# A change to a kernel

A Trainium2 kernel in raw Bass. Each change is traced through the code before it is run; then its result is given, and at the end why.

## The inputs

From the reference program:

~~~python
D_MODEL = 2048
BATCH = 1
SEQ = 256
DEPTH = 2
N_A_LAYERS = DEPTH // 2
N_B_LAYERS = DEPTH - N_A_LAYERS
SSM_WIDTH = D_MODEL // 2
SSM_GROUP = 16
SSM_GROUPS = SSM_WIDTH // SSM_GROUP
SSM_STATE = 64
DT_MIN = 0.001
DT_MAX = 0.1
N_HEADS = 16
HEAD_DIM = 128
N_KV_HEADS = 4
HEADS_PER_KV = N_HEADS // N_KV_HEADS
ATTN_WIDTH = N_HEADS * HEAD_DIM
KV_WIDTH = N_KV_HEADS * HEAD_DIM
N_BRANCH = 3
CMP_BLOCK = 32
CMP_STRIDE = 16
SEL_BLOCK = 64
N_SELECT = 16
WINDOW = 512
Q_BLOCK = 64
B_IN_WIDTH = ATTN_WIDTH * (1 + N_BRANCH) + N_BRANCH * N_HEADS
LN_EPS = 1e-5
DEEPNORM_ALPHA = (2 * DEPTH) ** 0.25
DEEPNORM_BETA = (8 * DEPTH) ** -0.25
MASK_VALUE = -1e30
FORCE_SCORE = 1e6
N_RET_HEADS = D_MODEL // (2 * HEAD_DIM)
N_NA_HEADS = D_MODEL // (2 * HEAD_DIM)
N_DIFF_HEADS = D_MODEL // (2 * HEAD_DIM)
N_X_HEADS = 4
X_HEAD_DIM = 128
N_MEM = 256
GRID_W = 64
NA_WIN_ROWS = 8
NA_WIN_COLS = 16
RET_CHUNK = 128
ATTN_BLOCK = 128
FFN_HIDDEN = -((-8 * D_MODEL) // (3 * 256)) * 256
def setup_inputs(seed=0):
    out = dict(first_inputs(seed))
    for name, value in second_inputs(seed + 1).items():
        if name != "x":
            out[name + "_2"] = value
    return out
def setup_inputs(seed=0):
    import zlib
    import numpy as np
    out = dict(_drawn_inputs(seed))
    spreads = {}
    factors = {'a_lam_re': 64.0,
     'a_lam_im': 48.056,
     'a_log_dt': 50.376,
     'a_b_re': 64.0,
     'a_b_im': 64.0,
     'a_c_re': 64.0,
     'a_c_im': 64.0,
     'a_b_glu': 8.0,
     'cmp_pos_k': 8.0,
     'cmp_pos_v': 8.0,
     'norm_xattn_g_2': 8.0,
     'norm_mem_g_2': 8.0,
     'norm_ffn_g_2': 2.766,
     'ret_out_g_2': 5.851,
     'na_q_g_2': 8.0,
     'na_k_g_2': 8.0,
     'na_rpb_2': 3.428,
     'diff_q_g_2': 7.781,
     'diff_k_g_2': 5.177,
     'lambda_k2_2': 3.317,
     'diff_out_g_2': 5.717,
     'xq_g_2': 8.0,
     'xk_g_2': 8.0}
    for name, (base, spread) in spreads.items():
        noise = np.random.default_rng([zlib.crc32(name.encode()), seed]).standard_normal(out[name].shape)
        drawn = base * np.exp(spread * noise) if base else spread * noise
        out[name] = jnp.asarray(drawn.astype(out[name].dtype))
    for name, factor in factors.items():
        out[name] = (out[name] * factor).astype(out[name].dtype)
    return out
~~~

## The kernel

This version passes the check below. Parts that the changes do not touch are left out, as marked.

~~~python
import math
from itertools import chain as join
from contextlib import ExitStack
import numpy as np
import concourse.bass as bass
from concourse import mybir
F32 = mybir.dt.float32
F32R = mybir.dt.float32r
ALU = mybir.AluOpType
ACT = mybir.ActivationFunctionType
AX_X = mybir.AxisListType.X
P = 128
D = 2048
T = 256
# ... lines 15 to 21 left out
SSM_TILES = 8
STATES = 64
GROUP = 16
NH = 16
DH = 128
# ... lines 27 to 36 left out
XH = 4
# ... lines 38 to 40 left out
DEPTH = 2
# ... lines 42 to 46 left out
ROUND = 1.5 * 2.0 ** 23
# ... lines 48 to 61 left out
        self.eng, self.sem, self.n = eng, sem, 0
    def add(self, ins):
        ins.then_inc(self.sem, 1)
        self.n += 1
    def settle(self):
        self.eng.wait_ge(self.sem, self.n)
class Dense:
    def __init__(self, plan, src, kt, cols, blocks, chunks, style, iters=1, hidden=False, joined=False):
        self.src, self.kt, self.cols, self.blocks, self.style = src, kt, cols, blocks, style
# ... lines 71 to 79 left out
    def pair(self, c):
# ... lines 81 to 93 left out
def program(nc, a, out):
    ctx = ExitStack()
    with ctx:
# ... lines 97 to 100 left out
        def sem(name):
            return ctx.enter_context(nc.semaphore(name))
# ... lines 103 to 126 left out
        mem_v = sb("mem_v", P, DEPTH, MT, XH * DH)
        score = sb("score", P, 2, 512)
        probT = sb("probT", P, 2, 512)
        ident = sb("ident", P, P)
# ... lines 131 to 133 left out
        earlier = sb("earlier", P, MT, T)
        later = causal
        time_row = earlier[:, 0, :]
        ssm = causal[:, :, :].rearrange("p m t -> p (m t)").rearrange("p (k j) -> p k j", j=32)
        cmp_mask = sb("cmp_mask", P, MT, NCMP)
        row_ok = sb("row_ok", P, MT)
        state_half = sb("state_half", P, 2)
# ... lines 141 to 144 left out
        colsA = sb("colsA", P, P)
# ... lines 146 to 173 left out
        psA = ps("psA", P, 2, 512)
        psB = ps("psB", P, 512)
        psC = ps("psC", P, 512)
        turn_banks = [psA[:, 0, :], psA[:, 1, :], psB[:, :], psC[:, :]]
        def area(at, *shape):
            n = int(np.prod(shape))
            v = arena[:, at:at + n]
            if len(shape) == 2:
                return v.rearrange("p (a b) -> p a b", a=shape[0])
            if len(shape) == 3:
                return v.rearrange("p (a b c) -> p a b c", a=shape[0], b=shape[1])
            return v
        hs = area(10752, MT, D)
# ... lines 187 to 197 stand in the diff
        ln_out = area(4608, 4, 2, T)
        kcT = area(0, KVH + 1, T)
        vcT = area(1280, KVH + 1, T)
        ksT = area(2560, KVH, T)
        kwT = area(3584, KVH, T)
        v_slc = area(4608, MT, 512)
        v_win = area(5632, MT, 512)
        qT = area(6656, NH // 2, T)
        zT = area(8704, NH // 2, T)
        gate_w = area(8704, FT, NGATE)
        gate_T = area(8704, T)[0:NGATE, :]
        oT = area(10752, NH, T)
        rqT, rkT, rgT = (area(2048 * k, H8, T) for k in range(3))
        rv = area(6144, MT, H8 * DH)
        nqT, nkT, nv = area(12288, H8, T), rkT, rv
        table = area(8192, H8, 2 * T)
        dqT, dkT = area(0, NH, T), area(4096, NH, T)
        alibi = [area(12288 + 512 * k, MT, T) for k in range(2)]
        dv = area(8192, MT, D)
        xqT = area(0, XH, T)
        silu_g, hid_f, up_left = (ffn_tmp[:, k, :, :] for k in range(3))
        A_RE, A_IM, A_DT, A_D, A_BGLU = 0, 32, 64, 96, 104
# ... lines 220 to 253 left out
            sem("scores_ready"), sem("scores_biased"), sem("max_ready"), sem("exp_ready"))
        probs_ready, probs_turned, probT_ready, o_ready, o_used = (
            sem("probs_ready"), sem("probs_turned"), sem("probT_ready"), sem("o_ready"), sem("o_used"))
# ... lines 257 to 262 stand in the diff
        phase_ready, trig_ready, bu_ready, bu_read = (
            sem("s5_phase_ready"), sem("s5_trig_ready"), sem("s5_bu_ready"), sem("s5_bu_read"))
        h_ready, y_ready, y_summed, gelu_done, glu_mixed = (
# ... lines 266 to 380 left out
        for part in (*nsa[0], *nsa[1], na, xat[0], dif, xat[1]):
# ... lines 382 to 409 left out
        for part in (norm_mem, norm_ret, norm_na, norm_x[0], norm_c, norm_do, norm_x[1]):
# ... lines 411 to 448 left out
        def await_chunk(eng, ph, c):
            eng.wait_ge(drained[ph.pair(c)], (ph.chunk0 + c) // 2 + 1)
        def await_turn(eng, call):
            eng.wait_ge(turned_l, FT * (call + 1))
        def take_left(act, ph, i, c, dst):
            act.wait_ge(blocks_done, ph.blocks_before(i, c, ph.blocks))
            first = 2 * ph.pair(c)
            act.copy(dst, acc[:, first:first + 2, 0:T]).then_inc(left_out, 1)
# ... lines 457 to 462 left out
        def drain_chunk(eng, ph, i, c, fn):
# ... lines 464 to 468 left out
            fn(i, c, src).then_inc(drained[ph.pair(c)], 1)
# ... lines 470 to 572 left out
        def _(pool):
# ... lines 574 to 594 left out
            for h in range(2):
                chain.add(pool.memset(state_half[STATES * h:STATES * (h + 1), h:h + 1], 1.0))
            chain.settle()
            chain.add(pool.affine_select(out=group_quarter[:, :, :], in_=group_quarter[:, :, :],
                                         compare_op=ALU.is_ge, fill=0.0, base=0,
                                         pattern=[[-GROUP, 2], [-2 * GROUP, 4]], channel_multiplier=1))
            chain.settle()
            chain.add(pool.affine_select(out=group_quarter[:, :, :], in_=group_quarter[:, :, :],
                                         compare_op=ALU.is_ge, fill=0.0, base=GROUP - 1,
                                         pattern=[[GROUP, 2], [2 * GROUP, 4]], channel_multiplier=-1))
# ... lines 605 to 622 left out
            chain.add(pool.iota(time_row, [[1, T]], base=0, channel_multiplier=0,
# ... lines 624 to 627 left out
            for k, name in enumerate(("a_b_re", "a_b_im")):
                pool.dma_start(b_raw[:, k, :].rearrange("p (j c) -> p j c", c=GROUP),
                               a[name][0].rearrange("(j h) q c -> (h q) j c", h=2)).then_inc(b_landed, 16)
            for k, name in enumerate(("a_c_re", "a_c_im")):
                pool.dma_start(c_raw[:, k, :].rearrange("p (f q) -> p f q", q=STATES),
                               a[name][0].rearrange("(f g) c q -> (g c) f q", f=8)).then_inc(b_landed, 16)
            pool.dma_start(rpb_pad[:, GRID - WIN_C:GRID - WIN_C + RPB_C],
# ... lines 635 to 646 stand in the diff
            def phase(q):
                i, j = s5_pair(q)
                sin, cos = s5_sin[q % 2], s5_cos[q % 2]
# ... lines 650 to 664 stand in the diff
            pool.wait_ge(c_signed, 1)
            pool.wait_ge(bbar_ready, 1)
            widen(0)
# ... lines 668 to 675 left out
            def load_ln(l):
                for k, name in enumerate(("ln_g", "ln_b")):
# ... lines 678 to 719 left out
        def _(pe):
# ... lines 721 to 741 left out
            def turn_chunk(call, ph, i, c):
                j = i * ph.body + c
                pe.wait_ge(drained[ph.pair(c)], ph.pair_uses(i, c) + 1)
# ... lines 745 to 780 left out
            def one_block(ph, i, c, b, turn_call=None, splits=(), hidden_before=None, late=None, tiles=None):
                xH, xL = inputs_at.get(id(ph), (actH, actL))
                if b == 0 and ph.chunk0 + c >= 2:
                    pe.wait_ge(drained[ph.pair(c)], ph.pair_uses(i, c))
                pair = acc[:, 2 * ph.pair(c):2 * ph.pair(c) + 2, :]
# ... lines 786 to 841 left out
            def glu_half(c, k):
                ph = s5_glu
                if k == 0 and ph.chunk0 + c >= 2:
                    pe.wait_ge(drained[ph.pair(c)], ph.pair_uses(0, c))
# ... lines 846 to 970 left out
            def attend(part):
                for t in range(len(part) + 3):
                    if t < len(part):
# ... lines 974 to 979 left out
                        for m, at, K in spans(u):
                            ins = pe.matmul(psA[:, n % 2, at:at + K], u["q"][:, m * P:(m + 1) * P],
# ... lines 982 to 984 left out
                    if 0 <= t - 1 < len(part):
# ... lines 986 to 990 left out
                        for m, at, K in spans(u):
                            for kt in range(-(-K // P)):
                                w = min(P, K - kt * P)
                                to = kt * T + (0 if "causal" in u and kt == 1 else m * P)
                                ins = pe.transpose(psB[0:w, to:to + P],
                                                   score[:, n % 2, at + kt * P:at + kt * P + w], ident[:, :])
                        ins.then_inc(probs_turned, 1)
                    if 0 <= t - 2 < len(part):
# ... lines 999 to 1006 left out
                        for o in range(u["halves"]):
                            for kt in range(kts):
                                w = min(P, K - kt * P)
                                first = P if "causal" in u and kt == 1 else 0
                                ins = pe.matmul(psC[:, o * T + first:(o + 1) * T], u["v"](kt, o),
# ... lines 1012 to 1020 left out
            second = acc[:, 2 * s5_u.pair(1), :]
            pe.transpose(second[:, 0:P], rowsA[:, :], ident[:, :])
            pe.transpose(second[:, P:2 * P], rowsB[:, :], ident[:, :])
            pe.transpose(second[:, 2 * P:3 * P], rowsC[:, :], ident[:, :]).then_inc(cols_turned, 1)
            u_blocks = block_steps(s5_u, TURN_X)
            next(u_blocks)
            next(u_blocks)
            pe.wait_ge(cols_copied, 3)
# ... lines 1029 to 1072 stand in the diff
                    await_chunk(pe, kv_mem[0][1], 0)
                yield from turn_steps(TURN_MEM[l], hs, RMS_MEM)
            items = join(u_blocks, block_steps(s5_z), *(join(mem_turn(l), block_steps(kv_mem[l][0], TURN_MEM[l]),
                                                   block_steps(kv_mem[l][1])) for l in range(DEPTH)))
            s5_turn(0)
            next(items)
            s5_inputs(0)
            alternate(s5_steps(), items, S5_FILL)
            next(items)
            s5_outputs(HALVES - 1)
            for c in range(0, s5_glu.body, 2):
                glu_half(c, 0)
# ... lines 1085 to 1091 left out
            for s, (ph, src) in enumerate(zip(cmp_w1, (kcT, vcT))):
# ... lines 1093 to 1095 left out
                for b in range(ph.blocks):
                    n = ph.block0 + b
                    pe.wait_ge(landed[n % SLOTS], 16 * (n // SLOTS + 1))
                    for j in range(16):
                        at = 16 * b + j
                        ins = pe.matmul(psA[:, s, 0:(KVH + 1) * NCMP], ring[:, n % SLOTS, j * P:(j + 1) * P],
# ... lines 1102 to 1109 left out
            pe.matmul(psC[:, 0:2], mean_of[:, :], lam[:, 0:2], start=True, stop=True).then_inc(lam_sum, 1)
            pe.wait_ge(gate_l, 1)
            for k in range(FT):
                pe.matmul(psB[0:NGATE, :].rearrange("p (h t) -> p h t", h=2), gateH[:, k, :], act2[:, k, :, :],
                          start=k == 0, stop=False)
                ins = pe.matmul(psB[0:NGATE, T:2 * T], gateL[:, k, :], actH[:, k, :], start=False, stop=k == FT - 1)
# ... lines 1116 to 1118 left out
            pe.matmul(psC[:, 0:KVH * NCMP], w2[:, 0, :], cmp_hid[:, 0, :], start=True, stop=True)\
# ... lines 1120 to 1122 left out
            for m in range(MT):
                ins = pe.transpose(psB[:, m * NGATE:(m + 1) * NGATE], gate_T[:, m * P:(m + 1) * P],
                                   ident[0:NGATE, 0:NGATE])
# ... lines 1126 to 1240 left out
        def _(act):
# ... lines 1242 to 1259 left out
            def norm_out(call, l):
                for n in range(8 * call, 8 * call + 8):
# ... lines 1262 to 1268 left out
                    if n % 2 == 0:
                        act.wait_ge(ln_filled, 2 * (8 * l + n - 8 * call) + 2)
                        act.copy(actH[:, k:k + 2, :], ln_out[:, n % 4, :, :]).then_inc(ln_high, 1)
# ... lines 1272 to 1281 left out
            def split_weights(slot, split_slot, number, landings, first, halves=(0, 1)):
                act.wait_ge(landed[slot], landings)
                for k in halves:
# ... lines 1285 to 1287 left out
                    act.copy(wH[:, split_slot, cols], ring[:, slot, cols]).then_inc(h_made, 1)
# ... lines 1289 to 1321 left out
            def row_factors(rms):
                act.wait_ge(row_spread, DEFERRED.index(rms) + 1)
                act.copy(row_factor, psA[:, 0, 0:T]).then_inc(row_kept, 1)
# ... lines 1325 to 1344 left out
            def cross_probT(u):
# ... lines 1346 to 1348 left out
                act.copy(probT[:, n % 2, :], psB[:, :]).then_inc(probT_ready, 1)
            def cross_high(l, u):
                act.wait_ge(o_ready, u["n"] + 1)
                act.activation(xoH[:, u["q_head"], :], psC[:, 0:T], ACT.Identity).then_inc(cross_highs, 1)
# ... lines 1353 to 1422 left out
            def attend(part):
                for t in range(len(part) + 3):
# ... lines 1425 to 1433 left out
                    if 0 <= t - 1 < len(part):
# ... lines 1435 to 1441 left out
                        act.copy(probT[0:w, n % 2, 0:size], psB[0:w, 0:size]).then_inc(probT_ready, 1)
# ... lines 1443 to 1452 left out
            def small_numbers():
                act.wait_ge(cols_turned, 1)
                second = acc[:, 2 * s5_u.pair(1), :]
                act.copy(colsA[:, :], second[:, 0:P]).then_inc(cols_copied, 1)
                act.wait_ge(cols_copied, 1)
                act.activation(ssm[:, 0, :], colsA[:, A_DT:A_DT + 32], ACT.Exp).then_inc(step_sizes, 1)
                act.copy(colsB[:, :], second[:, P:2 * P]).then_inc(cols_copied, 1)
                act.copy(colsC[:, :], second[:, 2 * P:3 * P]).then_inc(cols_copied, 1)
                yield
                act.wait_ge(s5_exp, 1)
                act.activation(ssm[:, 1, :], ssm[:, 1, :], ACT.Exp).then_inc(s5_exp, 1)
                act.wait_ge(s5_frac0, 1)
                act.activation(ssm[:, 4, :], ssm[:, 3, :], ACT.Sin, scale=TURN).then_inc(s5_trig0, 1)
                chain.add(act.activation(ssm[:, 5, :], ssm[:, 3, :], ACT.Abs))
                chain.settle()
                act.activation(ssm[:, 5, :], ssm[:, 5, :], ACT.Sin, scale=-TURN, bias=consts[:, 2:3])\
# ... lines 1469 to 1482 left out
                for k in range(2):
                    cols = slice(k * D // 2, (k + 1) * D // 2)
# ... lines 1485 to 1488 left out
            def u_steps():
                numbers = small_numbers()
                next(numbers)
                for _ in block_steps(s5_u, lambda i, c, src: act.activation(
                        uT[:, bass.ds(i * 4 + 2 * c, 2), :], src, ACT.Identity)):
# ... lines 1494 to 1498 left out
            def s5_trig(q):
                sin, cos = s5_sin[q % 2], s5_cos[q % 2]
                act.wait_ge(phase_ready, q + 1)
                act.activation(sin, cos, ACT.Sin, scale=TURN).then_inc(trig_ready, 1)
                chain.add(act.activation(cos, cos, ACT.Abs))
                chain.settle()
                act.activation(cos, cos, ACT.Sin, scale=-TURN, bias=consts[:, 2:3]).then_inc(trig_ready, 1)
# ... lines 1506 to 1511 stand in the diff
                act.activation(g, g, ACT.Gelu_apprx_tanh).then_inc(gelu_done, 1)
            def s5_steps():
# ... lines 1514 to 1522 stand in the diff
            def mem_v_out(dst):
                return lambda i, c, src: act.activation(dst[:, :, :], src, ACT.Identity)
            def mem_keep(ph, dst):
# ... lines 1526 to 1529 left out
            items = join(
                u_blocks, block_steps(s5_z, lambda i, c, src: act.activation(
                    zT5[:, bass.ds(i * 4 + 2 * c, 2), :], src, ACT.Silu)),
                *(join(turn_steps(TURN_MEM[l], G_MEM + 16 * l), mem_keep(kv_mem[l][0], mem_kT[:, l]),
                       mem_keep(kv_mem[l][1], mem_v[:, l])) for l in range(DEPTH)))
            s5_trig(0)
            s5_turned(0)
            next(items)
            alternate(s5_steps(), items, S5_FILL)
            next(items)
            act.wait_ge(gelu_done, 1)
            act.wait_ge(y_ready, HALVES - 1)
            split_piece(S_GELU, 0)
            s5_gelu(1)
            act.wait_ge(gelu_done, 2)
            split_piece(S_GELU, 1)
            drain_chunk(act, kv_mem[1][1], 0, 0, mem_v_out(mem_v[:, 1]))
            def glu_gate(i, c, src):
                for f in range(2):
                    ft = 2 * c + f
                    ins = act.activation(glT[:, ft, :], src[:, f, :], ACT.Sigmoid,
                                         bias=colsA[:, A_BGLU + ft:A_BGLU + ft + 1])
# ... lines 1552 to 1555 left out
            for c, _ in enumerate(block_steps(s5_glu, glu_gate)):
# ... lines 1557 to 1567 left out
            for s, ph in enumerate(cmp_w1):
                dense(kv_slc[s], ksT[:, 2 * s:2 * s + 2, :])
                act.copy(mark[:, s:s + 1], consts[:, 0:1]).then_inc(h_made, 2 * ph.blocks)
                n = ph.block0 + ph.blocks
                split_weights(n % SLOTS, n % SPLIT_SLOTS, n - ph.blocks, 16 * (n // SLOTS + 1), n)
            for s in range(2):
                act.wait_ge(cmp_bias_ready, s + 1)
                act.activation(cmp_hid[:, s, :], psA[:, s, 0:KVH * NCMP], ACT.Gelu_apprx_tanh,
# ... lines 1576 to 1578 left out
            act.copy(gateH[:, :, :], gate_w).then_inc(gate_h, 1)
            dense(kv[0])
            act.wait_ge(lam_sum, 1)
            act.activation(lam[:, 2:4], psC[:, 0:2], ACT.Exp, scale=float(P)).then_inc(lam_exp, 1)
# ... lines 1583 to 1587 left out
            act.copy(gate_T, psB[0:NGATE, 0:T]).then_inc(gate_left, 1)
# ... lines 1589 to 1650 left out
            def silu_gates(i):
                for c in range(2):
                    act.wait_ge(drained[ab_rg.pair(c)], ab_rg.pair_uses(i, c) + 1)
# ... lines 1654 to 1660 left out
            def tail_act(l, turns):
# ... lines 1662 to 1664 left out
                for part, (ffn_in, ffn_out) in enumerate(parts):
# ... lines 1666 to 1669 left out
                    def hidden_high(i):
                        act.wait_ge(drained[ffn_in.pair(1)], ffn_in.pair_uses(i, 1) + 1)
                        act.activation(hidH[:, 2 * i:2 * i + 2, :], hid_f, ACT.Identity).then_inc(hid_h, 1)
                    for i in range(ffn_in.iters):
# ... lines 1674 to 1684 left out
                        wait_past(act, drained[ffn_in.pair(1)], ffn_in.pair_uses(i, 1))
# ... lines 1686 to 1688 left out
                        act.wait_ge(drained[ffn_in.pair(0)], ffn_in.pair_uses(i, 0) + 1)
# ... lines 1690 to 1741 left out
        def _(dve):
# ... lines 1743 to 1785 left out
            def layer_norm(call, l, turn_call):
# ... lines 1787 to 1792 left out
                for n in range(8 * turn_call, 8 * turn_call + 8):
# ... lines 1794 to 1801 left out
                    dve.tensor_tensor(actL[:, k:k + 2, :], full, high.bitcast(F32), ALU.subtract).then_inc(turned_l, 2)
# ... lines 1803 to 1819 left out
            def turn_steps(call, gain=None):
                for n in range(8 * call, 8 * call + 8):
                    dve.wait_ge(turned_h, 2 * n + 2 - 16 * sum(call > at for at in TURN_LN))
                    for f in range(2):
# ... lines 1824 to 1826 left out
                        dve.scalar_tensor_tensor(out=actL[:, k, :], in0=bank, scalar=scale,
                                                 in1=actH[:, k, :].bitcast(F32), op0=ALU.mult,
                                                 op1=ALU.subtract).then_inc(turned_l, 1)
# ... lines 1830 to 1837 left out
            def split(which):
                src, n, high, low = SPLITS[which]
                for k in range(0, n, 4):
                    dve.wait_ge(act_h, split_steps(which) + k // 4 + 1)
                    dve.tensor_tensor(low[:, k:k + 4, :], src[:, k:k + 4, :], high[:, k:k + 4, :].bitcast(F32),
                                      ALU.subtract).then_inc(act_l, 1)
            def split_weights(slot, split_slot, number):
                for k in range(2):
                    cols = slice(k * HALF, (k + 1) * HALF)
                    dve.wait_ge(h_made, number * 2 + (k + 1))
                    dve.tensor_tensor(wL[:, split_slot, cols], ring[:, slot, cols],
                                      wH[:, split_slot, cols].bitcast(F32), ALU.subtract).then_inc(l_made, 1)
# ... lines 1850 to 1861 left out
            def cross_probs(u):
# ... lines 1863 to 1867 left out
                dve.tensor_tensor(s, s, f.unsqueeze(2).to_broadcast([P, MT, T]), ALU.mult).then_inc(probs_ready, 1)
# ... lines 1869 to 1873 left out
            def cross_attention(l, steps, last_stats):
# ... lines 1875 to 1891 left out
                by_row_factor(dst, add_right(dve, xq, 0, 1, dst, dst)).then_inc(drained[xq.pair(1)], 1)
# ... lines 1893 to 1906 left out
            def one_block(ph, i, c, b, fn, then=None, rms=None):
# ... lines 1908 to 1910 left out
                if b == ph.blocks - 1 and ph.joined:
# ... lines 1912 to 1917 left out
                    ins.then_inc(drained[ph.pair(c)], 1)
# ... lines 1919 to 2037 left out
            def residual(ph, factor_, statistics=True, turns=None, beside=None):
                def add(i, c, src):
                    x = xtok[:, :, bass.ts(i * ph.body + c, ph.cols)]
                    if ph.hidden:
                        for m in range(MT):
                            ins = dve.scalar_tensor_tensor(out=x[:, m, :], in0=src[:, m, :], scalar=rstd[:, m:m + 1],
                                                           in1=x[:, m, :], op0=ALU.mult, op1=ALU.add)
                        return ins
                    if factor_ == 1.0:
                        return dve.tensor_tensor(x, x, src, ALU.add)
                    return dve.scalar_tensor_tensor(out=x, in0=x, scalar=factor_, in1=src, op0=ALU.mult,
                                                    op1=ALU.add)
                def chunk_stats(i, c):
                    dve.wait_ge(drained[ph.pair(c)], ph.pair_uses(i, c) + 1)
# ... lines 2052 to 2101 left out
            dve.tensor_copy(rowsA[64:96, :].rearrange("j (h p) -> j h p", h=2),
                            ldt2[64:96, :].unsqueeze(2).to_broadcast([32, 2, STATES])).then_inc(s5_dt, 1)
# ... lines 2104 to 2109 left out
            def small(out_, x, y, op):
                chain.add(dve.tensor_tensor(ssm[:, out_, :], x, y, op))
                chain.settle()
            def scaled_by(out_, x, s1, s2, op0, op1):
                chain.add(dve.tensor_scalar(ssm[:, out_, :], x, s1, s2, op0, op1))
                chain.settle()
            def V(k):
                return ssm[:, k, :]
            def later_numbers():
# ... lines 2119 to 2121 left out
                for k_gain, q_gain, n in ((C_NAK, C_NAQ, 1), (C_DK, C_DQ, 1), (C_XK, C_XQ, 2)):
                    chain.add(dve.scalar_tensor_tensor(
                        out=colsA[:, k_gain:k_gain + n], in0=colsA[:, k_gain:k_gain + n], scalar=SCALE,
                        in1=colsA[:, q_gain:q_gain + n], op0=ALU.mult, op1=ALU.mult))
                chain.add(dve.tensor_tensor(lam[:, 0:1], colsA[:, C_LAM:C_LAM + 1], colsA[:, C_LAM + 1:C_LAM + 2],
# ... lines 2127 to 2129 left out
                dve.tensor_tensor(lam[:, 1:2], colsA[:, C_LAM + 2:C_LAM + 3], colsA[:, C_LAM + 3:C_LAM + 4],
                                  ALU.mult).then_inc(lam_prod, 1)
                dve.tensor_tensor(decay[:, 2, :], decay[:, 0, :], decay[:, 1, :], ALU.max).then_inc(lg_abs, 1)
            def last_numbers():
                dve.wait_ge(lam_exp, 1)
                chain.add(dve.tensor_tensor(lam[:, 4:5], lam[:, 3:4], lam[:, 2:3], ALU.subtract))
# ... lines 2136 to 2140 left out
                chain.add(dve.tensor_tensor(decay[:, 3, :], decay[:, 3, :], decay[:, 2, :], ALU.subtract))
            def small_numbers():
                re, im = colsA[:, A_RE:A_RE + 32], colsA[:, A_IM:A_IM + 32]
                dve.wait_ge(step_sizes, 1)
                dve.tensor_tensor(V(1), re, V(0), ALU.mult).then_inc(s5_exp, 1)
                small(2, im, V(0), ALU.mult)
                scaled_by(6, V(2), 1.0 / TWO_PI, ROUND, ALU.mult, ALU.add)
                scaled_by(6, V(6), ROUND, None, ALU.subtract, ALU.bypass)
                for c in (PI2_A, PI2_B, PI2_C):
                    chain.add(dve.scalar_tensor_tensor(out=V(2), in0=V(6), scalar=-c, in1=V(2), op0=ALU.mult,
                                                       op1=ALU.add))
# ... lines 2152 to 2163 stand in the diff
                chain.add(dve.reciprocal(V(9), V(9)))
                chain.settle()
                small(10, V(7), re, ALU.mult)
                small(11, V(8), im, ALU.mult)
                small(10, V(10), V(11), ALU.add)
                small(12, V(10), V(9), ALU.mult)
                small(10, V(8), re, ALU.mult)
                small(11, V(7), im, ALU.mult)
                small(10, V(10), V(11), ALU.subtract)
                small(13, V(10), V(9), ALU.mult)
# ... lines 2174 to 2182 left out
            def s5_bbar():
                def per_state(v):
                    return v.unsqueeze(2).to_broadcast([P, 32, GROUP])
                def wide(v):
                    return v.rearrange("p (j c) -> p j c", c=GROUP)
                dve.wait_ge(b_landed, 64)
                br, bi = wide(b_raw[:, 0, :]), wide(b_raw[:, 1, :])
                for k, (x, y, op) in enumerate(((br, bi, ALU.subtract), (bi, br, ALU.add))):
                    chain.add(dve.tensor_tensor(wide(bbar[:, k, :]), x, per_state(V(12)), ALU.mult))
                    chain.add(dve.tensor_tensor(wide(bbar_t), y, per_state(V(13)), ALU.mult))
# ... lines 2193 to 2198 stand in the diff
                next(numbers)
                for _ in block_steps(s5_u):
                    next(numbers, None)
                    yield
            u_blocks = u_steps()
            for _ in range(U_FIRST):
# ... lines 2205 to 2219 stand in the diff
                    dve.wait_ge(trig_ready, 2 * q + 2)
                    dve.tensor_tensor(gr, bur, cos, ALU.mult).then_inc(bu_read, 1)
                    dve.tensor_tensor(t1, bui, sin, ALU.mult).then_inc(bu_read, 1)
                    dve.tensor_tensor(gi, bui, cos, ALU.mult).then_inc(bu_read, 1)
                    dve.tensor_tensor(t2, bur, sin, ALU.mult).then_inc(bu_read, 1)
# ... lines 2225 to 2234 stand in the diff
                        s5_sum(q // 2 - 1)
                    chain.settle()
                    dve.scalar_tensor_tensor(out=t2, in0=gi, scalar=-1.0, in1=sin, op0=ALU.mult, op1=ALU.mult)\
                        .then_inc(h_ready, 1)
                    dve.tensor_tensor(t1, gi, cos, ALU.mult).then_inc(h_ready, 1)
# ... lines 2240 to 2242 left out
                    dve.tensor_tensor(gr, gr, cos, ALU.mult).then_inc(h_ready, 1)
# ... lines 2244 to 2250 left out
            s5_sum(SSM_TILES - 1)
            split_piece(S_GELU, 1)
            for c, _ in enumerate(block_steps(s5_glu)):
                x = glT[:, 2 * c:2 * c + 2, :]
                await_chunk(dve, s5_glu, c)
                chain.add(dve.tensor_tensor(x, x, gT[:, 2 * c:2 * c + 2, :], ALU.mult))
# ... lines 2257 to 2270 left out
            for s, x in enumerate((kcT, vcT)):
# ... lines 2272 to 2275 left out
            for s, ph in enumerate(cmp_w1):
# ... lines 2277 to 2288 left out
            dve.tensor_tensor(gateL[:, :, :], gate_w, gateH[:, :, :].bitcast(F32), ALU.subtract).then_inc(gate_l, 1)
            keep(kv[0], v_slc)
            dve.wait_ge(gate_left, 1)
            dve.tensor_tensor(gate_T, gate_T, psB[0:NGATE, T:2 * T], ALU.add).then_inc(gate_added, 1)
# ... lines 2293 to 2346 left out
            def retention():
                for t in range(H8 + 1):
# ... lines 2349 to 2357 left out
                    if t >= 1:
                        dve.wait_ge(ro_ready, t)
                        dve.tensor_copy(rqT[:, t - 1, :], psC[:, 0:T]).then_inc(ro_copied, 1)
# ... lines 2361 to 2391 left out
            def tail_dve(l, turns, last_stats):
# ... lines 2393 to 2397 left out
                for part, (ffn_in, ffn_out) in enumerate(parts):
# ... lines 2399 to 2402 left out
                    def up(i):
# ... lines 2404 to 2406 left out
                        dve.tensor_tensor(hid_f, hid_f, silu_g, ALU.mult).then_inc(drained[ffn_in.pair(1)], 1)
                    def hidden_low(i):
                        dve.wait_ge(drained[ffn_in.pair(1)], ffn_in.pair_uses(i, 1) + 1)
                        dve.wait_ge(hid_h, i + (pairs_done + 1))
                        dve.tensor_tensor(hidL[:, 2 * i:2 * i + 2, :], hid_f, hidH[:, 2 * i:2 * i + 2, :].bitcast(F32),
                                          ALU.subtract).then_inc(hid_l, 1)
                    for i in range(ffn_in.iters):
# ... lines 2414 to 2432 left out
                        by_row_factor(silu_g, ins).then_inc(drained[ffn_in.pair(0)], 1)
# ... lines 2434 to 2524 left out
~~~

## The check

Each version is built for the chip and then run in the instruction-level simulator with its race detector on. The run must end, and the outputs must be finite and agree with the reference within bounds. A version can fail by a data race, a semaphore race, a deadlock, NaN or inf, wrong values, a read of memory that it has not written, or a refusal by the build. The simulator fills memory that was never written with NaN and refuses most reads of bytes that still belong to an earlier tile.

## Change 1, to the kernel above

~~~diff
--- before.py
+++ after.py
@@ -187,11 +187,16 @@
         rowsA, rowsB, rowsC = area(8192, P), area(8320, P), area(8448, P)
         uT, zT5, glT = (area(2048 * k, 8, T) for k in range(3))
         gT = uT
-        s5_sin, s5_cos = ([area(4096 + 1024 * k + 512 * c, 2, T) for k in range(2)] for c in range(2))
-        s5_work = [[area(6144 + 2048 * k + 512 * c, 2, T) for c in range(4)] for k in range(2)]
+        PAIRS = T // 2
+        s5_sin, s5_cos = ([area(4096 + 512 * k + 256 * c, 2, PAIRS) for k in range(2)] for c in range(2))
+        s5_work = [[area(6144 + 1024 * k + 256 * c, 2, PAIRS) for c in range(4)] for k in range(2)]
+        feed = [area(5120 + 32 * k, 32) for k in range(2)]
+        by_re, by_im = area(5184, 2, P), area(5440, 2, P)
+        turned_pair = [area(8192 + 512 * k, 4, P) for k in range(2)]
+        bbar_pair = area(9216, 2, 512)
         b_raw, bbar_t = area(6144, 2, 512), area(7168, 512)
         turned_bc = [area(10240, 4, P), spare[:, :].rearrange("p (a b) -> p a b", a=4)]
-        wide_bc = mem_v[:, 1].rearrange("p m d -> p (m d)")[:, 0:512].rearrange("p (a b) -> p a b", a=4)
+        wide_bc = mem_v[:, 1].rearrange("p m d -> p (m d)")[:, 0:768].rearrange("p (a b) -> p a b", a=6)
         bbar = score
         c_raw = probT
         ln_rows = area(10752, 2, D)
@@ -257,6 +262,7 @@
         branch_summed = sem("branch_summed")
         cross_highs = sem("cross_attention_highs_made")
         lags_summed, alibi_ready = sem("lags_summed"), sem("alibi_ready")
+        feed_summed, pair_ready, s5_frac2 = sem("s5_feed_summed"), sem("s5_pair_ready"), sem("s5_frac2")
         s5_dt, s5_exp, s5_frac0, s5_trig0 = sem("s5_dt"), sem("s5_theta"), sem("s5_frac0"), sem("s5_trig0")
         bbar_ready, c_signed = sem("s5_bbar_ready"), sem("s5_c_signed")
         z_written, z_turned, z_copied = sem("s5_z_written"), sem("s5_z_turned"), sem("s5_z_copied")
@@ -635,12 +641,13 @@
                            a["na_rpb_2"][0].rearrange("h r c -> (h r) c")).then_inc(pad_landed, 16)
             def widen(i):
                 if i >= 1:
-                    pool.wait_ge(z_turned, i)
+                    pool.wait_ge(feed_summed, i)
                 for h in range(2):
-                    rows_b = wide_bc[:, 0:2, :].rearrange("p s (j h c) -> p s j h c", h=2, c=GROUP)[:, :, :, h, :]
-                    pool.tensor_scalar(
-                        rows_b, bbar[:, :, 4 * GROUP * i:4 * GROUP * (i + 1)].rearrange("p s (j c) -> p s j c", c=GROUP),
-                        state_half[:, h:h + 1], None, ALU.mult).then_inc(z_written, 1)
+                    for at, src in ((0, bbar), (4, bbar_pair)):
+                        rows_b = wide_bc[:, at:at + 2, :].rearrange("p s (j h c) -> p s j h c", h=2, c=GROUP)[:, :, :, h, :]
+                        pool.tensor_scalar(
+                            rows_b, src[:, :, 4 * GROUP * i:4 * GROUP * (i + 1)].rearrange("p s (j c) -> p s j c", c=GROUP),
+                            state_half[:, h:h + 1], None, ALU.mult).then_inc(z_written, 1)
                     pool.tensor_scalar(
                         wide_bc[:, 2:4, STATES * h:STATES * (h + 1)], c_raw[:, :, STATES * i:STATES * (i + 1)],
                         group_half[:, h:h + 1], None, ALU.mult).then_inc(z_written, 1)
@@ -650,15 +657,15 @@
                 if q >= 2:
                     pool.wait_ge(h_ready, 4 * (q - 1))
                 for k in range(2):
-                    chain.add(pool.tensor_scalar(cos[:, k, :], time_row, ssm[:, 3, 4 * i + j + k:4 * i + j + k + 1],
-                                                 None, ALU.mult))
+                    chain.add(pool.tensor_scalar(cos[:, k, :], time_row[:, 0:PAIRS],
+                                                 ssm[:, 15, 4 * i + j + k:4 * i + j + k + 1], None, ALU.mult))
                 chain.settle()
                 chain.add(pool.tensor_scalar(sin, cos, ROUND, None, ALU.add))
                 chain.settle()
                 chain.add(pool.tensor_scalar(sin, sin, ROUND, None, ALU.subtract))
                 chain.settle()
                 pool.tensor_tensor(cos, cos, sin, ALU.subtract).then_inc(phase_ready, 1)
-            pool.wait_ge(s5_frac0, 1)
+            pool.wait_ge(s5_frac2, 1)
             phase(0)
             pool.wait_ge(b_landed, 64)
             pool.tensor_scalar(c_raw[:, 1, :], c_raw[:, 1, :], -1.0, None, ALU.mult).then_inc(c_signed, 1)
@@ -1029,44 +1036,67 @@
             for _ in range(U_FIRST - 2):
                 next(u_blocks)
             def s5_turn(i):
-                pe.wait_ge(z_written, 4 * (i + 1))
+                pe.wait_ge(z_written, 6 * (i + 1))
                 if i >= 1:
-                    pe.wait_ge(z_copied, i)
+                    pe.wait_ge(z_copied, 2 * i)
                 for z in range(4):
-                    ins = pe.transpose(psB[:, z * P:(z + 1) * P], wide_bc[:, z, :], ident[:, :])
+                    pe.transpose(psB[:, z * P:(z + 1) * P], wide_bc[:, z, :], ident[:, :])
+                for z in range(2):
+                    ins = pe.transpose(psA[:, 0, T + z * P:T + (z + 1) * P], wide_bc[:, 4 + z, :], ident[:, :])
                 ins.then_inc(z_turned, 1)
+            def s5_feed(i):
+                for j in range(4):
+                    rows_ = slice(32 * j, 32 * (j + 1))
+                    for s in range(2):
+                        ins = pe.matmul(psA[rows_, 1, T:T + 32], wide_bc[:, s, rows_], turned_bc[i % 2][:, 2 + s, rows_],
+                                        start=s == 0, stop=s == 1)
+                ins.then_inc(feed_summed, 1)
             def s5_inputs(q):
                 i, j = s5_pair(q)
                 await_chunk(pe, s5_u, i // 2)
-                pe.wait_ge(z_copied, i + 1)
+                pe.wait_ge(z_copied, 2 * (i + 1))
+                if j == 0:
+                    s5_feed(i)
                 if q >= 1:
                     pe.wait_ge(bu_read, 4 * q)
                 for s in range(2):
-                    for k in range(2):
-                        rows_ = slice(32 * (j + k), 32 * (j + k + 1))
-                        ins = pe.matmul(psA[:, k, s * T:(s + 1) * T], turned_bc[i % 2][rows_, s, :],
-                                        uT[rows_, i, :], start=True, stop=True)
+                    for even in range(2):
+                        b_turned = (turned_bc[i % 2], turned_pair[i % 2])[even]
+                        for k in range(2):
+                            rows_ = slice(32 * (j + k), 32 * (j + k + 1))
+                            ins = pe.matmul(psA[:, k, s * PAIRS:(s + 1) * PAIRS], b_turned[rows_, s, :],
+                                            uT[rows_, i, 1 - even:T:2], start=even == 0, stop=even == 1)
                 ins.then_inc(bu_ready, 1)
             def s5_outputs(q):
                 i, j = s5_pair(q)
                 pe.wait_ge(h_ready, 4 * (q + 1))
                 if i >= 2:
                     pe.wait_ge(y_summed, i - 1)
+                pe.wait_ge(pair_ready, 3 * (i + 1))
+                even, odd = (psC[:, (i % 2) * T + PAIRS * e:(i % 2) * T + PAIRS * (e + 1)] for e in range(2))
                 for part in range(4):
                     for k in range(2):
                         rows_ = slice(32 * (j + k), 32 * (j + k + 1))
-                        ins = pe.matmul(psC[rows_, (i % 2) * T:(i % 2 + 1) * T], turned_bc[i % 2][:, 2 + part // 2, rows_],
-                                        s5_work[q % 2][part][:, k, :], start=part == 0, stop=part == 3)
+                        pe.matmul(odd[rows_, :], turned_bc[i % 2][:, 2 + part // 2, rows_],
+                                  s5_work[q % 2][part][:, k, :], start=part == 0, stop=part == 3)
+                for k in range(2):
+                    rows_ = slice(32 * (j + k), 32 * (j + k + 1))
+                    pe.matmul(even[rows_, :], feed[i % 2][rows_, :], uT[rows_, i, 0:T:2], start=True, stop=False)
+                for part in range(4):
+                    for k in range(2):
+                        rows_ = slice(32 * (j + k), 32 * (j + k + 1))
+                        ins = pe.matmul(even[rows_, 1:PAIRS], turned_pair[i % 2][:, 2 + part // 2, rows_],
+                                        s5_work[q % 2][part][:, k, 0:PAIRS - 1], start=False, stop=part == 3)
                 ins.then_inc(y_ready, 1)
             def s5_steps():
                 for q in range(HALVES):
+                    if q % 2 == 1 and (q + 1) // 2 < SSM_TILES:
+                        s5_turn((q + 1) // 2)
                     yield
                     if q >= 1:
                         s5_outputs(q - 1)
                     if q + 1 < HALVES:
                         s5_inputs(q + 1)
-                    if q % 2 == 0 and q // 2 + 1 < SSM_TILES:
-                        s5_turn(q // 2 + 1)
                     yield
             def mem_turn(l):
                 if l == 1:
@@ -1506,6 +1536,8 @@
             def s5_turned(i):
                 act.wait_ge(z_turned, i + 1)
                 act.copy(turned_bc[i % 2], psB[:, :].rearrange("p (a b) -> p a b", a=4)).then_inc(z_copied, 1)
+                act.copy(turned_pair[i % 2][:, 0:2, :], psA[:, 0, T:2 * T].rearrange("p (a b) -> p a b", a=2))\
+                    .then_inc(z_copied, 1)
             def s5_gelu(k):
                 act.wait_ge(y_summed, SSM_TILES // 2 * (k + 1))
                 g = gT[:, 4 * k:4 * k + 4, :]
@@ -1514,9 +1546,9 @@
                 for q in range(HALVES):
                     if q + 1 == HALVES:
                         s5_gelu(0)
-                    yield
-                    if q % 2 == 0 and q // 2 + 1 < SSM_TILES:
-                        s5_turned(q // 2 + 1)
+                    if q % 2 == 1 and (q + 1) // 2 < SSM_TILES:
+                        s5_turned((q + 1) // 2)
+                    yield
                     yield
                     if q + 1 < HALVES:
                         s5_trig(q + 1)
@@ -2152,12 +2184,18 @@
                     chain.settle()
                 scaled_by(3, V(2), 1.0 / TWO_PI, 0.5, ALU.mult, ALU.min)
                 dve.tensor_scalar(V(3), V(3), -0.5, None, ALU.max).then_inc(s5_frac0, 1)
+                dve.wait_ge(s5_frac0, 1)
+                scaled_by(6, V(3), 2.0, ROUND, ALU.mult, ALU.add)
+                scaled_by(6, V(6), ROUND, None, ALU.subtract, ALU.bypass)
+                dve.scalar_tensor_tensor(out=V(15), in0=V(3), scalar=2.0, in1=V(6), op0=ALU.mult,
+                                         op1=ALU.subtract).then_inc(s5_frac2, 1)
                 yield
                 dve.wait_ge(s5_trig0, 2)
                 dve.wait_ge(s5_exp, 2)
-                small(7, V(1), V(5), ALU.mult)
+                small(14, V(1), V(1), ALU.mult)
+                small(0, V(1), V(5), ALU.mult)
                 small(8, V(1), V(4), ALU.mult)
-                scaled_by(7, V(7), -1.0, None, ALU.add, ALU.bypass)
+                scaled_by(7, V(0), -1.0, None, ALU.add, ALU.bypass)
                 small(9, re, re, ALU.mult)
                 small(10, im, im, ALU.mult)
                 small(9, V(9), V(10), ALU.add)
@@ -2193,6 +2231,12 @@
                     chain.settle()
                     chain.add(dve.tensor_tensor(bbar[:, k, :], bbar[:, k, :], bbar_t, op))
                     chain.settle()
+                for k, op in enumerate((ALU.subtract, ALU.add)):
+                    chain.add(dve.tensor_tensor(wide(bbar_pair[:, k, :]), wide(bbar[:, k, :]), per_state(V(0)), ALU.mult))
+                    chain.add(dve.tensor_tensor(wide(bbar_t), wide(bbar[:, 1 - k, :]), per_state(V(8)), ALU.mult))
+                    chain.settle()
+                    chain.add(dve.tensor_tensor(bbar_pair[:, k, :], bbar_pair[:, k, :], bbar_t, op))
+                    chain.settle()
                 dve.engine_nop().then_inc(bbar_ready, 1)
             def u_steps():
                 numbers = small_numbers()
@@ -2205,15 +2249,31 @@
                 next(u_blocks)
             def s5_sum(i):
                 dve.wait_ge(y_ready, 2 * i + 2)
-                dve.scalar_tensor_tensor(out=gT[:, i, :], in0=uT[:, i, :], scalar=colsA[:, A_D + i:A_D + i + 1],
-                                         in1=psC[:, (i % 2) * T:(i % 2 + 1) * T], op0=ALU.mult, op1=ALU.add)\
-                    .then_inc(y_summed, 1)
+                dve.scalar_tensor_tensor(out=gT[:, i, :].rearrange("p (k e) -> p e k", e=2),
+                                         in0=uT[:, i, :].rearrange("p (k e) -> p e k", e=2),
+                                         scalar=colsA[:, A_D + i:A_D + i + 1],
+                                         in1=psC[:, (i % 2) * T:(i % 2 + 1) * T].rearrange("p (e k) -> p e k", e=2),
+                                         op0=ALU.mult, op1=ALU.add).then_inc(y_summed, 1)
+            def s5_pairs(i):
+                def of_states(v):
+                    return v[:, 4 * i:4 * i + 4].unsqueeze(1).unsqueeze(3).to_broadcast([P, 2, 4, 32])
+                def of_tiles(v):
+                    return v.rearrange("p s (j c) -> p s j c", j=4)
+                dve.wait_ge(z_copied, 2 * (i + 1))
+                dve.wait_ge(feed_summed, i + 1)
+                c_turned, pair = turned_bc[i % 2][:, 2:4, :], turned_pair[i % 2]
+                chain.add(dve.tensor_tensor(of_tiles(by_re), of_tiles(c_turned), of_states(V(0)), ALU.mult))
+                chain.add(dve.tensor_tensor(of_tiles(by_im), of_tiles(c_turned), of_states(V(8)), ALU.mult))
+                dve.tensor_copy(feed[i % 2], psA[:, 1, T:T + 32]).then_inc(pair_ready, 1)
+                chain.settle()
+                dve.tensor_tensor(pair[:, 2, :], by_re[:, 0, :], by_im[:, 1, :], ALU.add).then_inc(pair_ready, 1)
+                dve.tensor_tensor(pair[:, 3, :], by_re[:, 1, :], by_im[:, 0, :], ALU.subtract).then_inc(pair_ready, 1)
             def s5_steps():
                 for q in range(HALVES):
                     i, j0 = s5_pair(q)
                     sin, cos = s5_sin[q % 2], s5_cos[q % 2]
                     gr, t2, gi, t1 = s5_work[q % 2]
-                    bur, bui = psA[:, :, 0:T], psA[:, :, T:2 * T]
+                    bur, bui = psA[:, :, 0:PAIRS], psA[:, :, PAIRS:T]
                     if q >= 2:
                         dve.wait_ge(y_ready, q - 1)
                     dve.wait_ge(bu_ready, q + 1)
@@ -2225,10 +2285,12 @@
                     dve.wait_ge(bu_read, 4 * q + 4)
                     chain.add(dve.tensor_tensor(gr, gr, t1, ALU.add))
                     chain.add(dve.tensor_tensor(gi, gi, t2, ALU.subtract))
+                    if q % 2 == 0:
+                        s5_pairs(i)
                     yield
                     chain.settle()
                     for k in range(2):
-                        mag = ssm[:, 1, 4 * i + j0 + k:4 * i + j0 + k + 1].to_broadcast([P, T])
+                        mag = ssm[:, 14, 4 * i + j0 + k:4 * i + j0 + k + 1].to_broadcast([P, PAIRS])
                         for g in (gr, gi):
                             chain.add(dve.tensor_tensor_scan(g[:, k, :], mag, g[:, k, :], 0.0, ALU.mult, ALU.add))
                     if q >= 2 and q % 2 == 0:
~~~

### Trace

1. Hunks in order.
- Arena: `PAIRS` = 128. `s5_sin/s5_cos` 4096..5120, `feed` 5120..5184, `by_re` 5184..5440, `by_im` 5440..5696, `s5_work` 6144..8192, `turned_pair` 8192..9216, `bbar_pair` 9216..10240. `wide_bc` grows to 6 slabs.
- New semaphores `feed_summed`, `pair_ready`, `s5_frac2`.
- Pool `widen`: waits `feed_summed`, six writes per tile. `phase` reads ssm row 15.
- PE: `s5_turn` adds two transposes into `psA[:, 0, 256:512]`. `s5_feed` writes `psA[:, 1, 256:288]`. Inputs and outputs split into even and odd. The turn moves to odd q.
- ACT: second copy in `s5_turned`, moved to odd q.
- DVE: rows 15, 14, 0; `bbar_pair`; strided `s5_sum`; `s5_pairs`; half-width scans.

2. Arena overlaps. Does `turned_pair[0]` (8192..8704) overwrite `rowsA/B/C` (8192..8576) too early? PE reads them before `cols_turned`, and ACT's `small_numbers` waits on that ahead of `s5_turned(0)`. Closed. `b_raw` and `bbar_t` (6144..7680) lie under `s5_work`. They are used in `s5_bbar`, each step followed by `chain.settle()`, before `bbar_ready`. `feed` and `by_*` lie in `glT` (4096..6144); `glu_gate` follows ACT's `y_summed` wait in `s5_gelu(1)`. `bbar_pair` ends at 10240, where `turned_bc[0]` begins. `wide_bc` needs 768 columns; `mem_v[:, 1]` holds MT·512 = 1024, with MT = T/P = 2.

3. Row 0 of `ssm`. `small(0, ...)` overwrites the step sizes. Their DVE readers are the `s5_exp` multiply and `small(2, ...)`; the waits `s5_exp >= 2` and `chain.settle()` precede the write. Row 15 is columns 480..512 of the 512-wide view, in range. Row 6 is rewritten after `dve.wait_ge(s5_frac0, 1)`, and ACT reads only row 3.

4. Counts. `z_written` gains 2·(2+1) = 6 per tile, matching `6 * (i + 1)`. `z_copied` gains 2 per tile, matching `2 * i` and `2 * (i + 1)`. `pair_ready` gains 3, matching `3 * (i + 1)`. SSM_TILES = 8; `y_ready >= 2 * i + 2` gives HALVES = 16, i = q//2, j ∈ {0, 2}. The body of `s5_pair` and the calls `widen(i>=1)` are left out.

5. PE order: turn(0), inputs(0) with feed(0); q=0: inputs(1); q=1: turn(1), outputs(0), inputs(2) with feed(1); q=2: outputs(1), inputs(3); q=3: turn(2), outputs(2), inputs(4) with feed(2). Last: q=13 turn(7), q=14 inputs(15), then outputs(15). No cycle shows: turn(1) needs `widen(1)`, which needs `feed_summed >= 1` from feed(0), issued earlier. outputs(0) needs `pair_ready >= 3` from `s5_pairs(0)` at DVE q=0, which itself waits for `z_copied >= 2` and `feed_summed >= 1`.

6. Bank `psA[:, 0, :]`: does anything order the new transposes against DVE's reads of step q? The Trainium skill, "PSUM — Partial Sum Buffer", states that two engines on one bank and quadrant collide even at disjoint columns, so guarding is by bank.
- Readers at q=1: after `dve.wait_ge(bu_ready, 2)`, four `tensor_tensor` read `bur, bui = psA[:, :, 0:PAIRS], psA[:, :, PAIRS:T]`, both banks, 128 partitions. They raise `bu_read` from 4 to 8.
- Writer: `s5_turn(1)` comes after inputs(1) on PE and transposes into `psA[:, 0, T + z * P:...]`, 128 partitions.
- Its waits are `z_written >= 12` and `z_copied >= 2`. The second was met in the prologue. The first comes from `widen(1)`, whose printed wait is `feed_summed >= 1`.
- The last `bu_read` wait PE passed is `4 * q` = 4 in inputs(1), covering q=0 only.
- Could Pool carry the order? `phase(q)` waits `h_ready >= 4 * (q - 1)`. To cover DVE's q=1 reads, `h_ready >= 8`, that is `phase(3)`, would have to precede `widen(1)`. But `phase(q)` for q=3 ahead of `widen(1)` cannot be confirmed: Pool's loop is left out, and so are the lines that give the `mem_turn` filler its banks.
Finding so far: no printed line orders turn(1) against the q=1 reads of bank 0.

7. The ACT side of the same bank. `s5_turned(1)` waits `z_turned >= 2` only, then reads `psA[:, 0, T:2 * T]`. The DVE reads of q=1 have no printed relation to it; that page counts ScalarE read against VectorE read as a collision too. The same holds at q=3 (turn(2), PE has seen `bu_read >= 12`, the reads raise it to 16) and q=13 (seen 52, reads raise it to 56). In the old code the turn touched `psB` alone, so the pairing is new.

8. Bank `psA[:, 1, :]`: DVE's `tensor_copy(feed[i % 2], psA[:, 1, T:T + 32])` in `s5_pairs(0)`.
- It is issued after `dve.wait_ge(bu_read, 4)`, at DVE q=0.
- PE's inputs(1) waits `z_copied >= 2` and `bu_read >= 4`, then writes `psA[:, k, s * PAIRS:...]` for k = 1, on all 128 partitions.
- The first `pair_ready` wait on PE is in outputs(0), issued at q=1, after inputs(1).
Both sides are released by the same count, `bu_read >= 4`, and every line of both functions is printed. A PE write and a DVE read of bank 1 are unordered at disjoint columns. This does not depend on Pool's order. It repeats for every tile: pairs(3) against inputs(7) at `bu_read >= 28`, pairs(7) against inputs(15) at 60.

9. feed(1) against the q=1 reads. In inputs(2), `s5_feed(i)` stands above `pe.wait_ge(bu_read, 4 * q)`. But outputs(0) precedes it and waits `h_ready >= 4`, which covers q=0 only. So the write to bank 1 is unordered with the q=1 reads on printed lines. Against the earlier copy of the same bytes it is ordered, since outputs(0) waits `pair_ready >= 3`.

10. SBUF reuse. ACT's turned(2) overwrites `turned_bc[0]` and `turned_pair[0][:, 0:2]` after turn(2) at q=3; their last readers on PE, inputs(1) and outputs(1), precede it, and matmuls complete in program order by "TensorE: Matmul & The Clock Gate" of the Trainium skill; DVE's read of `turned_bc[0]` in `s5_pairs(0)` comes before the `pair_ready >= 3` that outputs(0) waits for. `s5_pairs(2)` rewrites `feed[0]` after `feed_summed >= 3`, which follows outputs(1). `widen(i)` follows feed(i-1), the last reader of `wide_bc`. These close.

11. Accumulation flags. Inputs: per bank k, each s opens with `start` at even=0 and closes at even=1 before the next s. Outputs: the odd group ends before the even group starts; the even start clears bits only, writes columns 0..127, and later matmuls add on 1..127. Each `rows_` is its own quadrant. The even-start matmul has K rows and output both at `rows_`. In inputs, row tile k goes to bank k. No fault here.

12. Arithmetic. Pair input is λ·B̄u[2n] + B̄u[2n+1]; the scan uses |λ|² (row 14) and doubled phase (row 15). With the imaginary slab negated, `pair[2]` = cr·λr − ci·λi and `pair[3]` = −(ci·λr + cr·λi), as needed. `feed` = Σ b_re·c_re − b_im·c_im, with input channel on partitions. The values look consistent.

13. Weighing. Counts, space and arithmetic hold. The faults are unordered accesses to psA banks by two engines. First met is step 8: the `feed` copy at q=0 against inputs(1), unordered on every schedule. Steps 6, 7 and 9 follow at q=1. The remaining doubt is whether the detector judges by bank rather than by bytes, since no byte-level race was found. The forecast is a PSUM bank conflict in the first tile.

Verdict before the run: it fails with a data race (chance of passing: 14 in 100).

### Result

The version failed with a data race.

~~~text
PsumBankConflict: PSUM bank conflict (core 0): PE WRITE(psA) and the earlier DVE READ(psA) both use PSUM bank 5, partitions 0-31, and nothing orders them: the earlier instruction is DVE instruction #81 and engine PE is only synchronized with DVE instructions through #76.
Prior Instruction I-28436 : DVE TensorCopy out=[dt.float32@arena_set+5120:[[14848, 128], [1, 32]]] in=[dt.float32@psA_set+768:[[1024, 128], [1, 32]]]  update:S[s5_pair_ready]++1
Current Instruction I-2004 :  PE Matmult out=[dt.float32@psA_set+512:[[1024, 128], [1, 128]]] in=[dt.float32@arena_set+1425409:[[14848, 32], [2, 128]], dt.float32@arena_set+1435648:[[14848, 32], [1, 128]]] start_tensor_calc=True stop_tensor_calc=False tile_size=(32, 128) tile_position=(96, 0) 
~~~

## Trying a fix

Step 8 found it: bank 5 is `psA[:, 1, :]`, DVE #81 is the `feed` copy in `s5_pairs(0)`, and I-2004 belongs to `s5_inputs(1)`. A repair must order that copy, and cover steps 6, 7 and 9, where turns and feeds run ahead of `bu_read`.

~~~diff
--- before.py
+++ after.py
@@ -1040,4 +1040,5 @@
                 if i >= 1:
                     pe.wait_ge(z_copied, 2 * i)
+                    pe.wait_ge(bu_read, 8 * i)
                 for z in range(4):
                     pe.transpose(psB[:, z * P:(z + 1) * P], wide_bc[:, z, :], ident[:, :])
@@ -1056,8 +1057,10 @@
                 await_chunk(pe, s5_u, i // 2)
                 pe.wait_ge(z_copied, 2 * (i + 1))
+                if q >= 1:
+                    pe.wait_ge(bu_read, 4 * q)
                 if j == 0:
                     s5_feed(i)
-                if q >= 1:
-                    pe.wait_ge(bu_read, 4 * q)
+                else:
+                    pe.wait_ge(pair_ready, 3 * (i + 1))
                 for s in range(2):
                     for even in range(2):
~~~

Odd inputs now follow the `feed` copy, and feeds follow the previous reads. `s5_turn(i)` runs at q = 2i-1, so 8i covers that step's four reads; ACT inherits the order through `z_turned`. Each count is raised by work already issued, so no cycle shows in printed lines. The risk is a left-out filler making DVE need later PE work, or a left-out transfer reaching `turned_pair` or `bbar_pair` early. Passing is somewhat likelier than not. Chance of passing: 66 in 100.

The patched version passed the check.

The pass confirms that the three edits together end the report, uncover no second fault and bring no deadlock; no edit was tested alone, and the patched version was not run on a chip. The patch cures the fault and undoes nothing. It gives up the overlap of an odd step's reads with the next turn. Odd inputs also wait for both `pair` results, although only the copy shares their bank. For i >= 1, `s5_turn(i)` stands before `s5_feed(i)` on PE and has already waited for the same count, 8i, so moving the `bu_read` wait above `s5_feed` adds no order of its own.

## Why change 1 failed

The deciding rule comes from the Trainium skill, "PSUM — Partial Sum Buffer", and the message agrees: two engines may not use one bank and quadrant at once, even at disjoint columns. That page reports a collision error and wrong reads on trn2, so a run on a chip would meet the fault whenever the two accesses overlap (not run). Before the change, the printed S5 functions used `psA` for `bur` and `bui` alone, ordered by `bu_ready` and `bu_read`, and turned tiles in `psB` behind `z_copied`.

The trace in hindsight. Step 8 decided it, naming both accesses and the missing wait. Step 3 is wrong in one clause: ACT reads rows 1 and 5 of `ssm` as well as row 3, though no printed ACT line reads row 6, so its conclusion stands. The result settles step 13's doubt: the detector judges by bank. Step 6 rested on the unprinted Pool loop, and no printed line shows which banks the `mem_turn` filler that it names uses; step 2 took `MT` = 2 without a printed definition. Step 2 did not trace the order from `bbar_ready` to DVE's first `s5_work` write, which runs through Pool's wait on `bbar_ready`, then `z_written`, `z_turned`, `z_copied` and `bu_ready`. The further conflicts of steps 6, 7 and 9 are not shown by the failing run, which ended at its first report. The patched version orders all of them on printed lines, with the turns and feeds still in `psA`.

To carry over. When a change parks a new result in spare columns of a PSUM bank that a pipelined loop already uses, check each new read or write against the other engines' accesses to that bank and quadrant in the same trip and in the neighbouring ones. Two accesses released by the same semaphore count are not ordered with each other by it.
